# A change to a kernel

A Trainium2 kernel in Tile for eight cores. Each change is traced through the code before it is run; then its result is given, and at the end why.

## The inputs

From the reference program:

~~~python
D_MODEL = 1024
BATCH = 1
SEQ = 256
DEPTH = 2
CHUNK = 64
Q_BLOCK = 128
RMS_EPS = 1e-6
FOX_HEADS = 4
FOX_HEAD_DIM = 64
DSA_HEADS = 4
DSA_HEAD_DIM = 64
DSA_KV_RANK = 128
IDX_HEADS = 8
IDX_HEAD_DIM = 32
IDX_TOPK = 256
RWKV_HEADS = 8
RWKV_HEAD_DIM = 64
RWKV_W_LORA = 64
RWKV_A_LORA = 64
RWKV_V_LORA = 32
RWKV_G_LORA = 128
RWKV_LN_EPS = 64e-5
FOX_W = FOX_HEADS * FOX_HEAD_DIM
DSA_W = DSA_HEADS * DSA_HEAD_DIM
RWKV_W = RWKV_HEADS * RWKV_HEAD_DIM
N_BRANCH = 3
GATE_W = N_BRANCH * D_MODEL
D_FF_DENSE = 2816
N_EXPERTS = 8
TOP_K_EXPERTS = 2
D_FF_EXPERT = 3584
FOX_COLS = (FOX_W, FOX_W, FOX_W, FOX_HEADS)
DSA_COLS = (DSA_W, DSA_KV_RANK, IDX_HEADS * IDX_HEAD_DIM, IDX_HEAD_DIM, IDX_HEADS)
RWKV_COLS = (RWKV_W, RWKV_W, RWKV_W, RWKV_W_LORA, RWKV_A_LORA, RWKV_G_LORA)
FOX_IN = sum(FOX_COLS)
DSA_IN = sum(DSA_COLS)
RWKV_IN = sum(RWKV_COLS)
D_IN = FOX_IN + DSA_IN + RWKV_IN + GATE_W
kernel_name = "hybrid_fox_dsa_rwkv7_moe_trunk"
~~~

The reference program's inputs, by name, type and shape, before any split over the cores:

~~~text
x: bfloat16 [1, 256, 1024]
w_in: bfloat16 [2, 1024, 6316]
b_gate: bfloat16 [2, 3072]
g_mix: bfloat16 [2, 1024]
fox_f_bias: bfloat16 [2, 4]
dsa_kv_norm: bfloat16 [2, 128]
dsa_w_uk: bfloat16 [2, 4, 64, 128]
dsa_w_uv: bfloat16 [2, 4, 128, 64]
rwkv_mu: bfloat16 [2, 1792]
rwkv_w0: bfloat16 [2, 512]
rwkv_w_up: bfloat16 [2, 64, 512]
rwkv_a0: bfloat16 [2, 512]
rwkv_a_up: bfloat16 [2, 64, 512]
rwkv_g_up: bfloat16 [2, 128, 512]
rwkv_k_k: bfloat16 [2, 512]
rwkv_k_a: bfloat16 [2, 512]
rwkv_r_k: bfloat16 [2, 8, 64]
rwkv_ln_g: bfloat16 [2, 512]
rwkv_ln_b: bfloat16 [2, 512]
vres_down: bfloat16 [1, 1024, 32]
vres_mu: bfloat16 [1, 32]
vres_up: bfloat16 [1, 32, 512]
vres_v0: bfloat16 [1, 512]
p_fox: bfloat16 [2, 256, 1024]
p_dsa: bfloat16 [2, 256, 1024]
p_rwkv: bfloat16 [2, 512, 1024]
w_out: bfloat16 [2, 1024, 1024]
g_ffn: bfloat16 [2, 1024]
ffn_w_gate: bfloat16 [1, 1024, 2816]
ffn_w_up: bfloat16 [1, 1024, 2816]
ffn_w_down: bfloat16 [1, 2816, 1024]
router_w: bfloat16 [1, 1024, 8]
router_b: bfloat16 [1, 8]
moe_w_gate: bfloat16 [1, 8, 1024, 3584]
moe_w_up: bfloat16 [1, 8, 1024, 3584]
moe_w_down: bfloat16 [1, 8, 3584, 1024]
g_final: bfloat16 [1024]
~~~

## The kernel

This version passes the check below. Parts that the changes do not touch are left out, as marked.

~~~python
import math
import numpy as np
import concourse.bass as bass
from concourse import mybir
F32 = mybir.dt.float32
BF = mybir.dt.bfloat16
A = mybir.ActivationFunctionType
OP = mybir.AluOpType
AX = mybir.AxisListType
GROUPS = [list(range(8))]
ALL = ("core_a", "core_b", "hbm")
HD = ("core_a", "core_b")
NEG = -1.0e30
CAP = 96
def input_shard_spec():
    return {
        "x": (None, ALL, None),
        "fox_f_bias": (None, HD),
        "dsa_w_uk": (None, HD, None, None),
        "dsa_w_uv": (None, HD, None, None),
        "rwkv_w0": (None, ALL),
        "rwkv_w_up": (None, None, ALL),
# ... lines 23 to 56 left out
    chunk = np.zeros((2, 128, 256), np.float32)
# ... lines 58 to 60 left out
        chunk[b] = np.where(j[None, :] // 64 <= q[:, None] // 64, 0.0, NEG)
# ... lines 62 to 71 left out
def body(tc, ins, outs, dbg=None):
    nc = tc.nc
    out = outs[0]
    V, S, G, T = nc.vector, nc.scalar, nc.gpsimd, nc.tensor
    tab = {k: nc.inline_tensor(v, name="tab_" + k) for k, v in tables().items()}
    def dump(name, ap):
        if dbg is not None and name in dbg:
            nc.sync.dma_start(out=dbg[name][tuple(slice(None) for _ in ap.shape)], in_=ap)
    from contextlib import ExitStack
    es = ExitStack()
    pool = lambda n, b=1, **k: es.enter_context(tc.tile_pool(name=n, bufs=b, **k))
    cp = pool("const")
    wp = pool("wts")
    bp = pool("big")
    sp = pool("state")
    pp = pool("ps", 2, space=bass.MemoryType.PSUM)
    np_ = pool("norm")
    cur = [None]
    class Phase:
        tile = staticmethod(lambda *a, **k: cur[0].tile(*a, **k))
    mp = Phase
    from contextlib import contextmanager
    @contextmanager
    def phase(n):
        with tc.tile_pool(name=n, bufs=1, reuse_waits="tile") as p:
            cur[0] = p
            yield
    def bank(tag="a", dt=F32, n=512):
        return pp.tile([128, n], dt, tag="bank" + tag, name="bank" + tag, bufs={"r": 4, "p": 2, "a": 2}[tag])
    tset = {"load": None, "used": []}
    LNEXP, TANH, SILU = "natural_log_exp_and_others", "exp_and_others", "silu_and_others"
    def nosync(i, to):
        tc.add_manual_dep(i, to.name, mybir.DependencyInfo(mybir.DependencyClass.NoSync, mybir.DependencyReason.DATA), reason="table order")
    def use_set(name):
        i = S.preload_act_table_set(name).ins
        for t in tset["used"]:
            nosync(i, t)
        if tset["load"] is not None:
            nosync(i, tset["load"])
        tset["load"], tset["used"] = i, []
    def act(*a, **k):
        i = S.activation(*a, **k).ins
        nosync(i, tset["load"])
        tset["used"].append(i)
    pid = nc.sync.partition_id()
    qb = pid % 2
    hd = pid // 2
    held = [None]
    def ld(t, src):
        i = nc.sync.dma_start(out=t, in_=src).ins
        if held[0] is not None:
            nosync(i, held[0])
    @contextmanager
    def hold(h):
        t = sp.tile([1, 2], h.dtype, name="held")
        held[0] = nc.sync.dma_start(out=t[:], in_=h[0:1, 0:2]).ins
        yield
        held[0] = None
    xn = sp.tile([32, 1024], BF, tag="hn", name="xn")
    ld(xn[:], ins["x"][0])
    ident = cp.tile([128, 128], F32, name="ident")
    ld(ident[:], tab["ident"][:, :])
    identb = cp.tile([128, 128], BF, name="identb")
    V.tensor_copy(identb[:], ident[:])
    onesn = cp.tile([128, 128], F32, name="onesn")
    V.memset(onesn[:], 1.0 / 1024)
    ones1 = cp.tile([128, 256], F32, name="ones1")
    V.memset(ones1[:], 1.0)
    ones128 = cp.tile([128, 128], F32, name="ones128")
    V.memset(ones128[:], 1.0 / 128)
    eps = cp.tile([128, 4], F32, name="eps")
    for n, v in enumerate((1e-6, 1e-12, 64e-5, 1.0)):
        V.memset(eps[:, n : n + 1], v)
    gains = cp.tile([128, 5, 8], F32, name="gains")
    grow = bp.tile([40, 128], BF, name="grow", offset=2048)
# ... lines 147 to 151 left out
    V.tensor_copy(gains[:], psn[:, 0:40].rearrange("p (n k) -> p n k", n=5))
    both = lambda ap: ap.rearrange("l p c -> p l c")
    lb = bp.tile([128, 2, 256], BF, name="lb", offset=75008)
    ub = bp.tile([64, 2, 128], BF, name="ub", offset=76032)
    lf = wp.tile([128, 2, 256], F32, name="lf")
    uf = wp.tile([64, 2, 128], F32, name="uf")
    vec = [{}, {}]
    def columns(rows, width, names):
# ... lines 160 to 164 left out
        for l in range(2):
            vf = wp.tile([128, n * r // 2], F32, name="%s%d" % (names, l))
            V.tensor_copy(vf[:], psv[:, 0 : n * r].rearrange("p (c l) -> p c l", l=2)[:, :, l])
            om = wp.tile([128, n * r // 2], F32, name="%som%d" % (names, l))
            V.tensor_scalar(om[:], vf[:], -1.0, 1.0, OP.mult, OP.add)
            hf = wp.tile([128, n * r // 2], F32, name="%shf%d" % (names, l))
            V.tensor_scalar(hf[:], vf[:], 0.5, None, OP.mult)
            vec[l][names] = (vf, om, hf)
    def vectors_first():
        ld(lb[0:64, :, 0:64], both(ins["rwkv_w_up"][:, :, :]))
        ld(lb[64:128, :, 0:64], both(ins["rwkv_a_up"][:, :, :]))
        rows = bp.tile([12, 256], BF, name="vrow", offset=0)
        V.memset(rows[:], 0.0)
        mu = ins["rwkv_mu"]
        ld(rows[2:4, :], mu[:, 1536:1792])
        ld(rows[0:2, 0:192].rearrange("l (j c) -> l j c", j=3), mu[:, 0:1536].rearrange("l (j c) -> l j c", j=3)[:, :, bass.ds(pid * 64, 64)])
        for n, k in enumerate(("w0", "a0", "k_k", "k_a")):
            ld(rows[4 + 2 * n : 6 + 2 * n, 0:64], ins["rwkv_" + k][:, :])
        G.tensor_copy(lf[:, :, 0:64], lb[:, :, 0:64])
        columns(rows, 256, "a")
    def vectors_more():
        rows = bp.tile([16, 384], BF, name="vrow2", offset=1024)
        V.memset(rows[:], 0.0)
        V.memset(lb[:, :, 128:192], 0.0)
        for n, k in enumerate(("r_k", "ln_g", "ln_b")):
            src = ins["rwkv_" + k]
            ld(rows[2 * n : 2 + 2 * n, 0:64], src[:, 0, :] if k == "r_k" else src[:, :])
        ld(rows[7:8, 0:64], ins["vres_v0"][:, :])
        ld(rows[9:10, 0:32], ins["vres_mu"][:, :])
        ld(rows[10:12, 96:97], ins["fox_f_bias"][:, :])
        ld(rows[12:14, 0:128], ins["dsa_kv_norm"][:, :])
        ld(rows[14:16, :].rearrange("l (j c) -> l j c", j=3), ins["b_gate"][:, :].rearrange("l (j c) -> l j c", j=3)[:, :, bass.ds(pid * 128, 128)])
        ld(lb[:, :, 64:128], both(ins["rwkv_g_up"][:, :, :]))
        ld(lb[0:32, 1, 128:192], ins["vres_up"][0])
        ld(lb[:, :, 192:256], both(ins["dsa_w_uv"][:, 0]))
        ld(ub[:], both(ins["dsa_w_uk"][:, 0]))
        G.tensor_copy(lf[:, :, 64:256], lb[:, :, 64:256])
        G.tensor_copy(uf[:], ub[:])
        columns(rows, 384, "b")
    def weights(l, w, first):
        win = ins["w_in"][l]
        rows = lambda lo, n: win[:, bass.ds(lo, n)].rearrange("(k p) c -> p k c", p=128)
        X = 1452
        col = lambda ap: ap.unsqueeze(1)
        if not first:
            return more_weights(l, w, rows)
        wB = bp.tile([128, 8, 256], BF, name="wB", offset=54016)
        ld(wB[:], rows(X + 1536, 256))
        wRK = bp.tile([128, 8, 128], BF, name="wRK", offset=50176)
        for n in range(2):
            ld(wRK[:, :, n * 64 : n * 64 + 64], rows(X + n * 512 + pid * 64, 64))
        wVK = bp.tile([128, 8, 105], BF, name="wVK", offset=52224)
        ld(wVK[:, :, 0:64], rows(X + 1024 + pid * 64, 64))
        ld(wVK[:, :, 64:96], rows(1412, 32))
        ld(wVK[:, :, 96:97], rows(768 + hd, 1))
        ld(wVK[:, :, 97:105], rows(1444, 8))
        if l == 1:
            wV = bp.tile([128, 8, 32], BF, name="wV", offset=58112)
            ld(wV[:], ins["vres_down"][0].rearrange("(k p) c -> p k c", p=128))
            w["V"] = wV
        w["RK"], w["VK"], w["B"] = wRK, wVK, wB
    def more_weights(l, w, rows):
        wC = bp.tile([128, 8, 384], BF, name="wC", offset=58624)
        ld(wC[:], rows(1028, 384))
        wQ = bp.tile([128, 8, 256], BF, name="wQ", offset=64768)
        ld(wQ[:, :, 0:64], rows(772 + hd * 64, 64))
        for n in range(3):
            ld(wQ[:, :, n * 64 + 64 : n * 64 + 128], rows(n * 256 + hd * 64, 64))
        wG = bp.tile([128, 8, 384], BF, name="wG", offset=68864)
        for n in range(3):
            ld(wG[:, :, n * 128 : n * 128 + 128], rows(3244 + n * 1024 + pid * 128, 128))
        w["C"], w["Q"], w["G"] = wC, wQ, wG
    def late_weights(l, w):
        pr = bp.tile([128, 4, 1024], BF, name="pr", offset=76960)
        ld(pr[:], ins["p_rwkv"][l].rearrange("(x q) n -> x q n", q=4))
        pf = bp.tile([128, 4, 1024], BF, name="pf", offset=85152)
        pd = bp.tile([128, 4, 1024], BF, name="pd", offset=93344)
        for t, k in ((pf, "p_fox"), (pd, "p_dsa")):
            src = ins[k][l].rearrange("(h p q) n -> h p (q n)", h=4, q=4)
            for h in range(4):
                ld(t[h * 32 : h * 32 + 32].rearrange("p q n -> p (q n)"), src[h].unsqueeze(0).to_broadcast([2, 16, 4096]))
        w["p"] = (pf, pd, pr)
    def out_weights(l, w):
        wo = bp.tile([128, 8, 1024], BF, name="wo", offset=101536)
        ld(wo[:], ins["w_out"][l].rearrange("(k p) n -> p k n", p=128))
        w["o"] = wo
    def exchanges(parts, pat, kind, **sizes):
        with tc.collective(replica_groups=GROUPS, shared_outs=[d for d, _ in parts], sems=len(parts)) as cc:
            inc = []
            for (d, s_), sem in zip(parts, cc.sems):
                inc.append(cc.remote_dma_broadcast_einops(d, s_, remote_sem=sem, **{kind: pat}, sizes=sizes or None))
            for (d, _), sem, n in zip(parts, cc.sems, inc):
                cc.wait_inc(sem, n, acquire=[d])
    def exchange(dst, src, pat, kind, **sizes):
        exchanges([(dst, src)], pat, kind, **sizes)
    xT = sp.tile([128, 8, 32], F32, name="xT")
    epsn, eps12, epsl, one_c = (eps[:, n : n + 1] for n in range(4))
    def lnexp_rsqrt(dst, src, p, bias):
        act(dst, src, A.Ln, bias=bias[:p])
        act(dst, dst, A.Exp, scale=-0.5)
    def norm(gi, *dts):
        sq = np_.tile([128, 8, 32], F32, name="nsq")
        S.activation(sq[:], xT[:], A.Square)
        xg = np_.tile([128, 8, 32], F32, name="nxg")
        V.tensor_tensor(xg[:], xT[:], gains[:, gi, :].unsqueeze(2).to_broadcast([128, 8, 32]), OP.mult)
        s1 = np_.tile([128, 32], F32, name="ns1")
        V.tensor_reduce(out=s1[:], in_=sq[:].rearrange("p k t -> p t k"), op=OP.add, axis=AX.X)
        ps = bank()
        T.matmul(ps[:, :32], lhsT=onesn[:], rhs=s1[:], start=True, stop=True)
        ri = np_.tile([128, 32], F32, name="nri")
        lnexp_rsqrt(ri[:], ps[:, :32], 128, epsn)
        hs = []
        for dt in dts or (F32,):
            h = np_.tile([128, 8, 32], dt, name="nh" if dt == F32 else "nhb")
            V.tensor_tensor(h[:], xg[:], ri[:].unsqueeze(1).to_broadcast([128, 8, 32]), OP.mult)
            hs.append(h)
        return hs if dts else hs[0]
    def natural(hb, hn):
        psn = bank("a", BF, 1024)
        for k in range(8):
            T.transpose(psn[:32, k * 128 : k * 128 + 128], hb[:, k, :], identb[:])
        S.copy(hn[:, 0:512], psn[:32, 0:512])
        V.tensor_copy(hn[:, 512:1024], psn[:32, 512:1024])
    def hilo(hi, lo, src, eng=None):
        S.copy(hi, src)
        V.tensor_tensor(lo, src, hi, OP.subtract)
    def gather_h(h):
        hs = sp.tile([128, 2, 8, 32], BF, name="hs")
        V.tensor_copy(hs[:, 0], h[:])
        V.tensor_tensor(hs[:, 1], h[:], hs[:, 0], OP.subtract)
        both = [sp.tile([128, 8, 8, 32], BF, name="hA%d" % x) for x in range(2)]
        exchanges(
            [(both[x][:].rearrange("p r k t -> p r (k t)"), hs[:, x].rearrange("p k t -> p (k t)")) for x in range(2)],
            "R p f -> S p R f", "repeat")
        warm(hs[:, 1].rearrange("p k t -> p (k t)"), 20)
        return both
    def warm(src, n):
        ps = bank("a")
        for _ in range(n):
            T.matmul(ps[:, 0:256], lhsT=identb[:], rhs=src[:, 0:256], start=True, stop=True)
    def proj(ps, w, c0, n, h):
        for i in range(16):
            x, k = i // 8, i % 8
            T.matmul(ps, lhsT=w[:, k, c0 : c0 + n], rhs=h[x][:, :, k, :], start=(i == 0), stop=(i == 15))
    cm = {}
    def consts2():
        lv = cp.tile([128, 7, 128], BF, name="lv")
        ld(lv[:].rearrange("p l c -> p (l c)"), tab["lv"][:, :])
        lvT = cp.tile([128, 7, 128], BF, name="lvT")
        ld(lvT[:].rearrange("p l c -> p (l c)"), tab["lvT"][:, :])
        si = cp.tile([128, 256], BF, name="si")
        ld(si[:], tab["si"][:, :])
        causal = cp.tile([128, 256], BF, name="causal")
        ld(causal[:], tab["causal"][bass.ds(qb, 1)][0])
        chunk = cp.tile([128, 256], BF, name="chunk")
        ld(chunk[:], tab["chunk"][bass.ds(qb, 1)][0])
        qsel = cp.tile([128, 2], F32, name="qsel")
        ld(qsel[:], tab["qsel"][bass.ds(qb, 1)][0])
        isel = cp.tile([128, 2, 16], F32, name="isel")
        for b in range(2):
            V.tensor_scalar(isel[96:105, b, 0:9], ident[96:105, 96:105], qsel[96:105, b : b + 1], None, OP.mult)
        cm.update(isel=isel, lv=lv, lvT=lvT, si=si, causal=causal, chunk=chunk, qsel=qsel)
    def mix_layer(l, w, hA, after, mid):
        vf, om, hf = vec[l]["a"]
        vl_, oml, _ = vec[l]["b"]
        lfl, ufl = lf[:, l], uf[:, l]
        alias = {
            "AKT": "wal", "RBT": "ksq", "RKT": "kr", "Tm": "lw", "Xs": "kT",
            "yn": "iP", "mg": "cT", "m2": "cn", "mh": "fk", "ol": "qi", "ql": "z0", "pTd": "rl0", "lgd": "rl1",
            "orw": "aT", "fvT": "gl", "bgv": "bo", "vl": "rl0", "sv": "rl1", "dv": "lgf", "MR": "Lz", "U": "P",
        }
        def tl(shape, n, dt=F32):
            return mp.tile(shape, dt, tag=alias.get(n, n), name=n)
        hq = []
        for x in range(2):
            t = sp.tile([128, 4, 8, 32], BF, name="hq%d" % x)
            ld(t[:], hA[x][:, bass.ds(qb * 4, 4)])
            hq.append(t)
        after()
        c2 = lambda ps, n=256: ps[:, 0:n].rearrange("p (c t) -> p c t", c=2)
        def shift(ps, n, c):
            t1 = mp.tile([128, 256], F32, tag="pm", bufs=2, name="pm")
            G.memset(t1[:n, 0:1], 0.0)
            S.activation(t1[:n, 1:256], ps[:n, 0:255], A.Copy, scale=c[:n])
            return t1
        def mixout(dst, ps, t1, rows, c):
            lo, n = rows
            V.scalar_tensor_tensor(dst, ps[lo : lo + n, 0:256], c[lo : lo + n], t1[lo : lo + n, :], OP.mult, OP.add)
        def sigmoid(dst, src, bias):
            if bias is None:
                V.tensor_scalar(dst, src, -80.0, None, OP.max)
            else:
                V.tensor_scalar(dst, src, bias, -80.0, OP.add, OP.max)
            act(dst, dst, A.Exp, scale=-1.0)
            act(dst, dst, A.Ln, bias=one_c[: dst.shape[0]])
            act(dst, dst, A.Exp, scale=-1.0)
        psB = bank("p")
        proj(psB[:, :256], w["B"], 0, 128, hA)
        t1 = shift(psB, 128, vf[:, 1:2])
        wal = tl([128, 256], "wal")
        mixout(wal[:], psB, t1, (0, 128), om[:, 1:2])
        act(wal[0:64, :], wal[0:64, :], A.Tanh)
        psw = bank("r")
        T.matmul(psw[:64, 0:256], lhsT=lfl[0:64, 0:64], rhs=wal[0:64, :], start=True, stop=True)
# ... lines 369 to 380 left out
        t1 = shift(psA, 128, vf[:, 0:1])
# ... lines 382 to 397 left out
        P, iP = tl([64, 2, 129], "P"), tl([64, 2, 128], "iP")
# ... lines 399 to 407 left out
        AR = tl([64, 2, 2, 128], "AR")
# ... lines 409 to 428 left out
        MR = tl([128, 2, 128], "MR")
        RBT = tl([128, 2, 128], "RBT")
        AKT = tl([128, 2, 128], "AKT")
        RKT = tl([128, 2, 128], "RKT")
# ... lines 433 to 435 left out
        m = mp.tile([128, 2, 128], F32, tag="MTl", bufs=2, name="MTl1")
# ... lines 437 to 441 left out
        for n in range(2, 7):
            m = mp.tile([128, 2, 128], F32, tag="MTl", bufs=2, name="MTl%d" % n)
# ... lines 444 to 471 left out
        S.copy(BKn[:], pst[:, 0:128])
        psV = bank("p")
        proj(psV[:105, :256], w["VK"], 0, 105, hA)
        t1 = shift(psV, 64, vf[:, 6:7])
        vT = tl([64, 256], "vT") if l == 1 else sp.tile([64, 256], F32, name="vfirst")
        mixout(vT[:], psV, t1, (0, 64), om[:, 6:7])
        kidx = tl([128, 256], "kidx")
        for n in range(4):
            (S.copy if n % 2 else V.tensor_copy)(kidx[n * 32 : n * 32 + 32, :], psV[64:96, 0:256])
        fw_ = tl([128, 256], "fw")
        V.tensor_copy(fw_[96:105, :], psV[96:105, 0:256])
# ... lines 483 to 500 left out
        for c in range(2):
            T.transpose(pst[:, c * 64 : c * 64 + 64], vT[:, c * 128 : c * 128 + 128], ident[0:64, 0:64])
        S.copy(Vn[:], pst[:, 0:128].rearrange("p (c v) -> p c v", c=2))
        psG = bank("p")
        proj(psG[:, :256], w["B"], 128, 128, hA)
        t1 = shift(psG, 128, vf[:, 7:8])
        gl = tl([128, 256], "gl")
        mixout(gl[:], psG, t1, (0, 128), om[:, 7:8])
        sigmoid(gl[:], gl[:], None)
        bo = tl([64, 256], "bo")
        V.scalar_tensor_tensor(bo[:], rT[:], vl_[0:64, 0:1], k2[:], OP.mult, OP.mult)
# ... lines 512 to 521 left out
        U = tl([128, 2, 64], "U")
# ... lines 523 to 531 left out
        ST = tl([64, 64], "ST")
# ... lines 533 to 550 left out
        yn = tl([128, 2, 64], "yn")
# ... lines 552 to 564 left out
        def send(so, nm_):
            od = sp.tile([128, 4, 64], BF, name="od" + nm_)
            exchange(od[:], so[:].rearrange("p s h t -> p s (h t)"), "R (p q) S e -> S (R p) q e", "rearrange", q=4)
            return od
        def send_half(ps, nm_):
            so = sp.tile([64, 8, 2, 32], BF, name="so" + nm_)
            o3 = ps[:64, 0:128].rearrange("p (s t) -> p s t", t=32)
            for b in range(2):
                q = cm["qsel"][0:64, b : b + 1]
                hi = so[:, b * 4 : b * 4 + 4, 0, :]
                S.activation(hi, o3, A.Copy, scale=q)
                V.scalar_tensor_tensor(so[:, b * 4 : b * 4 + 4, 1, :], o3, q, hi, OP.mult, OP.subtract)
            return send(so, nm_)
        so = sp.tile([64, 8, 2, 32], BF, name="sor")
        hilo(so[:, :, 0, :], so[:, :, 1, :], orw[:].rearrange("p (s t) -> p s t", t=32))
        od_r = send(so, "r")
        qi = tl([128, 2, 128], "qi")
        ps = bank("p")
# ... lines 583 to 585 left out
        wi = tl([128, 16], "wi")
        ps = bank("a")
        for b in range(2):
            T.matmul(ps[:, 0:9], lhsT=fw_[96:105, b * 128 : b * 128 + 128], rhs=cm["isel"][96:105, b, 0:9], start=(b == 0), stop=(b == 1))
        V.tensor_copy(wi[:, 0:9], ps[:, 0:9])
        sc = tl([128, 256], "sc")
        for h in range(8):
            ps = bank("a")
            p0 = 32 * (h % 4)
            T.matmul(ps[:, 0:256], lhsT=qi[p0 : p0 + 32, h // 4, :], rhs=kidx[p0 : p0 + 32, :], start=True, stop=True)
            rl = mp.tile([128, 256], F32, tag="rl%d" % (h % 2), name="rl")
            S.activation(rl[:], ps[:, 0:256], A.Relu)
            V.scalar_tensor_tensor(sc[:], rl[:], wi[:, h + 1 : h + 2], (cm["chunk"] if h == 0 else sc)[:], OP.mult, OP.add)
        m8 = tl([128, 8], "m8")
# ... lines 600 to 603 left out
        def softmax_T(lg, nm_):
            mx, sm = tl([128, 1], "mx" + nm_), tl([128, 1], "sm" + nm_)
            V.reduce_max(mx[:], lg[:], axis=AX.X)
            V.tensor_scalar(mx[:], mx[:], -1.0, None, OP.mult)
            act(lg[:], lg[:], A.Exp, bias=mx[:], accum_out=sm[:])
            V.reciprocal(sm[:], sm[:])
            V.tensor_scalar(lg[:], lg[:], sm[:], None, OP.mult)
            ps = bank("a")
            for b in range(2):
                T.transpose(ps[:, b * 128 : b * 128 + 128], lg[:, b * 128 : b * 128 + 128], ident[:])
            pT = tl([128, 2, 128], "pT" + nm_)
            S.copy(pT[:], c2(ps))
            return pT
# ... lines 617 to 621 left out
        G.memset(fq[64:65, :], 1.0)
        cn = tl([128, 2, 128], "cn")
        cT = tl([128, 256], "cT")
        psc = bank("p")
        proj(psc[:, 0:256], w["C"], 0, 128, hA)
        cj = tl([128, 256], "cj")
        S.activation(cj[:], psc[:, 0:256], A.Square)
        ps = bank("a")
        T.matmul(ps[:, 0:256], lhsT=ones128[:], rhs=cj[:], start=True, stop=True)
        lnexp_rsqrt(cj[:], ps[:, 0:256], 128, epsn)
        V.scalar_tensor_tensor(cT[:], psc[:, 0:256], vl_[:, 6:7], cj[:], OP.mult, OP.mult)
        ps = bank("a")
# ... lines 634 to 636 left out
        ps = bank("a")
        T.matmul(ps[:, 0:128], lhsT=ufl, rhs=dq[:], start=True, stop=True)
        ql = tl([128, 128], "ql")
        S.activation(ql[:], ps[:, 0:128], A.Copy, scale=0.125)
        psl = bank("a")
        T.matmul(psl[:, 0:256], lhsT=ql[:], rhs=cT[:], start=True, stop=True)
        lg = tl([128, 256], "lgd")
        V.tensor_tensor(lg[:], psl[:, 0:256], sc[:], OP.add)
        pT = softmax_T(lg, "d")
# ... lines 646 to 648 left out
        ol = tl([128, 128], "ol")
        S.copy(ol[:], pso[:, 0:128])
        ps = bank("a")
# ... lines 652 to 655 left out
        fk = tl([65, 256], "fk")
        S.copy(fk[0:64, :], psk[0:64, 0:256])
        fvT = tl([128, 256], "fvT")
        S.copy(fvT[64:128, :], psk[64:128, 0:256])
        z0, z1 = (tl([128, 256], "z%d" % n)[96:97, :] for n in range(2))
        V.tensor_scalar(z0, fw_[96:97, :], vl_[96:97, 5:6], None, OP.add)
        V.scalar_tensor_tensor(z1, z0, -1.0, z0, OP.mult, OP.max)
        act(z1, z1, A.Exp, scale=-1.0)
        act(z1, z1, A.Ln, bias=one_c[96:97])
        V.tensor_scalar(z0, z0, 0.0, None, OP.min)
        V.tensor_tensor(z1, z1, z0, OP.subtract)
        V.tensor_tensor_scan(fk[64:65, :], ones1[96:97, :], z1, 0.0, OP.mult, OP.add)
# ... lines 668 to 672 left out
        psl = bank("a")
# ... lines 674 to 686 left out
        gTs = sp.tile([128, 3, 8, 32], F32, name="gTs")
        exchange(gTs[:], gs[:], "R p b (S t) -> S p b R t", "rearrange")
        mid()
        mg = tl([128, 8, 32], "mg")
        v5 = lambda ps: ps[:].rearrange("p (k h t) -> p k h t", k=8, h=2)
        for n, (od, p, br) in enumerate(((od_f, w["p"][0], 0), (od_d, w["p"][1], 1), (od_r, w["p"][2], 2))):
# ... lines 693 to 697 left out
            for x in range(2):
                first = n == 0 and x == 0
                m2 = mg if first else mp.tile([128, 8, 32], F32, tag=("cn", "kidx")[x], name="m2")
# ... lines 701 to 703 left out
        mh = tl([128, 8, 2, 32], "mh", BF)
        V.tensor_copy(mh[:, :, 0], mg[:])
        V.tensor_tensor(mh[:, :, 1], mg[:], mh[:, :, 0], OP.subtract)
        ps = bank("a")
# ... lines 708 to 713 left out
    def ffn_weights():
        fg = bp.tile([128, 8, 352], BF, name="fg", offset=32768)
        ld(fg[:], ins["ffn_w_gate"][0].rearrange("(k p) c -> p k c", p=128))
        fu = bp.tile([128, 8, 352], BF, name="fu", offset=38400)
        ld(fu[:], ins["ffn_w_up"][0].rearrange("(k p) c -> p k c", p=128))
        fd = bp.tile([128, 3, 1024], BF, name="fd", offset=44032)
        ld(fd[:, 0:2, :], ins["ffn_w_down"][0, 0:256, :].rearrange("(k p) n -> p k n", p=128))
        ld(fd[0:96, 2, :], ins["ffn_w_down"][0, 256:352, :])
        return fg, fu, fd
    def reduce_to_x(y, dt):
        yr = [mp.tile([128, 8, 4, 32], dt, name="yr%d" % n) for n in range(2)]
        exchanges([(yr[n][:], y[n][:]) for n in range(2)], "R p k (S t) -> S p R k t", "rearrange")
        for n in range(2):
            ys = mp.tile([128, 128], F32, name="ys%d" % n)
            V.tensor_reduce(out=ys[:], in_=yr[n][:].rearrange("p r k t -> p (k t) r"), op=OP.add, axis=AX.X)
            xh = xT[:, n * 4 : n * 4 + 4]
            V.tensor_tensor(xh, xh, ys[:].rearrange("p (k t) -> p k t", k=4), OP.add)
    def dense(fw, hA):
        fg, fu, fd = fw
        ah = mp.tile([128, 3, 2, 256], BF, name="ah")
        for b in range(3):
            n = 128 if b < 2 else 96
            pg, pu = bank("r"), bank("r")
            proj(pg[:n, :256], fg, b * 128, n, hA)
            proj(pu[:n, :256], fu, b * 128, n, hA)
            th = mp.tile([128, 256], F32, name="th")
            act(th[:n], pg[:n, :256], A.Tanh, scale=0.5)
            V.scalar_tensor_tensor(th[:n], th[:n], 1.0, pg[:n, :256], OP.add, OP.mult)
            V.scalar_tensor_tensor(th[:n], th[:n], 0.5, pu[:n, :256], OP.mult, OP.mult)
            hilo(ah[:n, b, 0, :], ah[:n, b, 1, :], th[:n])
        y = [mp.tile([128, 4, 256], F32, name="y%d" % n) for n in range(2)]
        for ob in range(8):
            ps = bank("p" if ob % 2 else "a")
            for i in range(6):
                b, x = i // 2, i % 2
                n = 128 if b < 2 else 96
                T.matmul(ps[:, :256], lhsT=fd[:n, b, ob * 128 : ob * 128 + 128], rhs=ah[:n, b, x, :], start=(i == 0), stop=(i == 5))
            (S.copy if ob % 2 else V.tensor_copy)(y[ob // 4][:, ob % 4, :], ps[:, :256])
        reduce_to_x(y, F32)
        dump("x2_0", xT[:])
    def moe():
        rwb = cp.tile([128, 8, 8], BF, name="rwb")
        ld(rwb[:], ins["router_w"][0].rearrange("(k p) e -> p k e", p=128))
        rwf = cp.tile([128, 8, 8], F32, name="rwf")
        G.tensor_copy(rwf[:], rwb[:])
        rbb = cp.tile([32, 8], BF, name="rbb")
        ld(rbb[:], ins["router_b"][0, :].partition_broadcast(32))
        iota = cp.tile([128, CAP], F32, name="iota")
        G.iota(iota[:], [[1, CAP]], base=0, channel_multiplier=0, allow_small_or_imprecise_dtypes=True)
        su = cp.tile([128, 128], F32, name="su")
        ld(su[:], tab["su"][:, :])
        hb, h = norm(3, BF, F32)
        hn = sp.tile([32, 1024], BF, name="hn")
        natural(hb, hn)
        hN = sp.tile([128, 2, 1024], BF, name="hN")
        exchange(hN[:], hn[:], "R (p i) f -> S (R p) i f", "repeat", i=2)
        ps = bank()
        for k in range(8):
            T.matmul(ps[:32, 0:8], lhsT=h[:, k, :], rhs=rwf[:, k, :], start=(k == 0), stop=(k == 7))
        lg = mp.tile([32, 8], F32, name="rlg")
        V.tensor_tensor(lg[:], ps[:32, 0:8], rbb[:], OP.add)
        mv = mp.tile([32, 8], F32, name="rmv")
        mi = mp.tile([32, 8], mybir.dt.uint32, name="rmi")
        V.max_with_indices(mv[:], mi[:], lg[:])
        mf = mp.tile([32, 2], F32, name="rmf")
        V.tensor_copy(mf[:], mi[:, 0:2])
        dd = mp.tile([32, 4], F32, name="rdd")
# ... lines 781 to 786 left out
        gsend = sp.tile([32, 8], F32, name="gsend")
        g1 = mp.tile([32, 8], F32, name="rg1")
# ... lines 789 to 792 left out
        ge = sp.tile([128, 2, 1], F32, name="ge")
# ... lines 794 to 797 left out
        mz = mp.tile([128, 3], F32, name="mz")
        V.memset(mz[:], 0.0)
        V.tensor_scalar(mz[:, 1:3], ge, 0.0, None, OP.is_gt)
        ps = bank()
        T.matmul(ps[:, 0:2], lhsT=su[:], rhs=mz[:, 1:3], start=True, stop=False)
        T.matmul(ps[:, 0:2], lhsT=ones1[:, 0:128], rhs=mz[:, 0:2], start=False, stop=True)
        pos = mp.tile([128, 2], F32, name="pos")
        V.tensor_scalar(pos[:], mz[:, 1:3], -1.0e6, 1.0e6, OP.mult, OP.add)
        V.tensor_tensor(pos[:], pos[:], ps[:, 0:2], OP.add)
        Pm = mp.tile([128, 2, CAP], BF, name="Pm")
        Pg = mp.tile([128, 2, CAP], BF, name="Pg")
# ... lines 809 to 814 left out
        PgT = mp.tile([CAP, 256], BF, name="PgT")
        S.copy(PgT[:], psp[:CAP, 0:256])
        hc = mp.tile([128, 8, CAP], BF, name="hc")
# ... lines 818 to 824 left out
        aw = mp.tile([128, 28, CAP], BF, name="aw")
        for c7 in range(7):
            wg, wu = moe_w["g"][c7], moe_w["u"][c7]
            for f in range(0, 4, 2):
# ... lines 829 to 833 left out
                si_ = mp.tile([128, 2 * CAP], F32, name="silu")
# ... lines 835 to 837 left out
        py = [bank('p'), bank('p')]
# ... lines 839 to 843 left out
        yc = mp.tile([CAP, 1024], BF, name="yc")
        V.tensor_copy(yc[:, 0:512], py[0][:CAP, :])
        S.copy(yc[:, 512:1024], py[1][:CAP, :])
        yT = mp.tile([128, 8, 256], BF, name="yT")
# ... lines 848 to 852 left out
        yr = mp.tile([128, 8, 8, 32], BF, name="yrb")
        exchange(yr[:], yT[:], "R p k (S t) -> S p R k t", "rearrange")
        ps = bank("p")
# ... lines 856 to 861 left out
    def moe_weights(n, first=()):
        for _ in range(n):
            i = slot[0]
            slot[0] += 1
            k, c = chunks[i]
            cs = slice(c * 512, c * 512 + 512)
            shape = [128, 4, 1024] if k == "d" else [128, 8, 512]
            t = bp.tile(shape, BF, name="mw%d" % i, offset=8192 * (i % 14))
            if k == "d":
                src = ins["moe_w_down"][0, 0, cs, :].rearrange("(f p) n -> p f n", p=128)
            else:
                src = ins["moe_w_gate" if k == "g" else "moe_w_up"][0, 0, :, cs].rearrange("(k p) c -> p k c", p=128)
            ld(t[:], src)
            moe_w[k].append(t)
    def final():
        (hb,) = norm(4, BF)
        hn = sp.tile([32, 1024], BF, tag="hn", name="on")
        natural(hb, hn)
        oN = sp.tile([128, 2, 1024], BF, tag="hN", name="oN")
        exchange(oN[:], hn[:], "R (p i) f -> S (R p) i f", "repeat", i=2)
        nc.sync.dma_start(out=out[0].rearrange("(q i) f -> q i f", i=2), in_=oN[:])
# ... lines 883 to 887 left out
    h0 = norm(0)
    w = [{}, {}]
    vectors_first()
    weights(0, w[0], True)
    hA = gather_h(h0)
    use_set(TANH)
    with hold(hA[1][:, 0, 0, :]):
        vectors_more()
        consts2()
        weights(0, w[0], False)
    fws = []
    def after0():
        late_weights(0, w[0])
        out_weights(0, w[0])
        fws.append(ffn_weights())
    def mid0():
        weights(1, w[1], True)
        weights(1, w[1], False)
    def after1():
        with hold(hA[1][:, 0, 0, :]):
            out_weights(1, w[1])
            moe_weights(4)
    with phase("mix0"):
        mix_layer(0, w[0], hA, after0, mid0)
    hA = gather_h(norm(2))
# ... lines 913 to 918 left out
    hA = gather_h(norm(1))
    use_set(TANH)
    with phase("mix1"):
        mix_layer(1, w[1], hA, after1, lambda: moe_weights(8))
    with phase("moe"):
        moe()
    use_set(LNEXP)
    final()
    es.close()
def kernel(tc, ins, outs):
    body(tc, ins, outs)
~~~

## The check

Each version is built for the chip and then run in the instruction-level simulator with its race detector on. The run must end, and the outputs must be finite and agree with the reference within bounds. A version can fail by a data race, a semaphore race, a deadlock, NaN or inf, wrong values, a read of memory that it has not written, or a refusal by the build. The simulator fills memory that was never written with NaN and refuses most reads of bytes that still belong to an earlier tile. Tile gives a tile its slot at its first write; tiles of one tag take their slots in the order in which the code first writes them, while other ready work may be reordered; a deadlock over slots is found when the kernel is built.

## Change 1, to the kernel above

~~~diff
--- before.py
+++ after.py
@@ -127,7 +127,7 @@
         held[0] = nc.sync.dma_start(out=t[:], in_=h[0:1, 0:2]).ins
         yield
         held[0] = None
-    xn = sp.tile([32, 1024], BF, tag="hn", name="xn")
+    xn = bp.tile([32, 1024], BF, name="xn", offset=4096)
     ld(xn[:], ins["x"][0])
     ident = cp.tile([128, 128], F32, name="ident")
     ld(ident[:], tab["ident"][:, :])
@@ -151,8 +151,8 @@
     T.transpose(psn[:, 0:40], grow[:], identb[0:40, 0:40])
     V.tensor_copy(gains[:], psn[:, 0:40].rearrange("p (n k) -> p n k", n=5))
     both = lambda ap: ap.rearrange("l p c -> p l c")
-    lb = bp.tile([128, 2, 256], BF, name="lb", offset=75008)
-    ub = bp.tile([64, 2, 128], BF, name="ub", offset=76032)
+    lb = bp.tile([128, 2, 256], BF, name="lb", offset=75648)
+    ub = bp.tile([64, 2, 128], BF, name="ub", offset=76672)
     lf = wp.tile([128, 2, 256], F32, name="lf")
     uf = wp.tile([64, 2, 128], F32, name="uf")
     vec = [{}, {}]
@@ -173,9 +173,10 @@
     def vectors_first():
         ld(lb[0:64, :, 0:64], both(ins["rwkv_w_up"][:, :, :]))
         ld(lb[64:128, :, 0:64], both(ins["rwkv_a_up"][:, :, :]))
-        rows = bp.tile([12, 256], BF, name="vrow", offset=0)
+        rows = bp.tile([14, 256], BF, name="vrow", offset=0)
         V.memset(rows[:], 0.0)
         mu = ins["rwkv_mu"]
+        ld(rows[12:14, 0:128], ins["dsa_kv_norm"][:, :])
         ld(rows[2:4, :], mu[:, 1536:1792])
         ld(rows[0:2, 0:192].rearrange("l (j c) -> l j c", j=3), mu[:, 0:1536].rearrange("l (j c) -> l j c", j=3)[:, :, bass.ds(pid * 64, 64)])
         for n, k in enumerate(("w0", "a0", "k_k", "k_a")):
@@ -191,8 +192,7 @@
             ld(rows[2 * n : 2 + 2 * n, 0:64], src[:, 0, :] if k == "r_k" else src[:, :])
         ld(rows[7:8, 0:64], ins["vres_v0"][:, :])
         ld(rows[9:10, 0:32], ins["vres_mu"][:, :])
-        ld(rows[10:12, 96:97], ins["fox_f_bias"][:, :])
-        ld(rows[12:14, 0:128], ins["dsa_kv_norm"][:, :])
+        ld(rows[10:12, 64:65], ins["fox_f_bias"][:, :])
         ld(rows[14:16, :].rearrange("l (j c) -> l j c", j=3), ins["b_gate"][:, :].rearrange("l (j c) -> l j c", j=3)[:, :, bass.ds(pid * 128, 128)])
         ld(lb[:, :, 64:128], both(ins["rwkv_g_up"][:, :, :]))
         ld(lb[0:32, 1, 128:192], ins["vres_up"][0])
@@ -210,42 +210,47 @@
             return more_weights(l, w, rows)
         wB = bp.tile([128, 8, 256], BF, name="wB", offset=54016)
         ld(wB[:], rows(X + 1536, 256))
+        wC = bp.tile([128, 8, 424], BF, name="wC", offset=58624)
+        ld(wC[:], rows(1028, 424))
+        wK = bp.tile([128, 8, 4, 32], BF, name="wK", offset=77184)
+        G.tensor_copy(wK[:], wC[:, :, 384:416].unsqueeze(2).to_broadcast([128, 8, 4, 32]))
+        w["B"], w["C"], w["K"] = wB, wC, wK
+    def more_weights(l, w, rows):
+        X = 1452
         wRK = bp.tile([128, 8, 128], BF, name="wRK", offset=50176)
         for n in range(2):
             ld(wRK[:, :, n * 64 : n * 64 + 64], rows(X + n * 512 + pid * 64, 64))
-        wVK = bp.tile([128, 8, 105], BF, name="wVK", offset=52224)
+        wVK = bp.tile([128, 8, 65], BF, name="wVK", offset=52224)
         ld(wVK[:, :, 0:64], rows(X + 1024 + pid * 64, 64))
-        ld(wVK[:, :, 64:96], rows(1412, 32))
-        ld(wVK[:, :, 96:97], rows(768 + hd, 1))
-        ld(wVK[:, :, 97:105], rows(1444, 8))
+        ld(wVK[:, :, 64:65], rows(768 + hd, 1))
+        w["RK"], w["VK"] = wRK, wVK
         if l == 1:
             wV = bp.tile([128, 8, 32], BF, name="wV", offset=58112)
             ld(wV[:], ins["vres_down"][0].rearrange("(k p) c -> p k c", p=128))
             w["V"] = wV
-        w["RK"], w["VK"], w["B"] = wRK, wVK, wB
-    def more_weights(l, w, rows):
-        wC = bp.tile([128, 8, 384], BF, name="wC", offset=58624)
-        ld(wC[:], rows(1028, 384))
-        wQ = bp.tile([128, 8, 256], BF, name="wQ", offset=64768)
+    def rest_weights(l, w):
+        win = ins["w_in"][l]
+        rows = lambda lo, n: win[:, bass.ds(lo, n)].rearrange("(k p) c -> p k c", p=128)
+        wQ = bp.tile([128, 8, 256], BF, name="wQ", offset=65408)
         ld(wQ[:, :, 0:64], rows(772 + hd * 64, 64))
         for n in range(3):
             ld(wQ[:, :, n * 64 + 64 : n * 64 + 128], rows(n * 256 + hd * 64, 64))
-        wG = bp.tile([128, 8, 384], BF, name="wG", offset=68864)
+        wG = bp.tile([128, 8, 384], BF, name="wG", offset=69504)
         for n in range(3):
             ld(wG[:, :, n * 128 : n * 128 + 128], rows(3244 + n * 1024 + pid * 128, 128))
-        w["C"], w["Q"], w["G"] = wC, wQ, wG
+        w["Q"], w["G"] = wQ, wG
     def late_weights(l, w):
-        pr = bp.tile([128, 4, 1024], BF, name="pr", offset=76960)
+        pr = bp.tile([128, 4, 1024], BF, name="pr", offset=79232)
         ld(pr[:], ins["p_rwkv"][l].rearrange("(x q) n -> x q n", q=4))
-        pf = bp.tile([128, 4, 1024], BF, name="pf", offset=85152)
-        pd = bp.tile([128, 4, 1024], BF, name="pd", offset=93344)
+        pf = bp.tile([128, 4, 1024], BF, name="pf", offset=87424)
+        pd = bp.tile([128, 4, 1024], BF, name="pd", offset=95616)
         for t, k in ((pf, "p_fox"), (pd, "p_dsa")):
             src = ins[k][l].rearrange("(h p q) n -> h p (q n)", h=4, q=4)
             for h in range(4):
                 ld(t[h * 32 : h * 32 + 32].rearrange("p q n -> p (q n)"), src[h].unsqueeze(0).to_broadcast([2, 16, 4096]))
         w["p"] = (pf, pd, pr)
     def out_weights(l, w):
-        wo = bp.tile([128, 8, 1024], BF, name="wo", offset=101536)
+        wo = bp.tile([128, 8, 1024], BF, name="wo", offset=103808)
         ld(wo[:], ins["w_out"][l].rearrange("(k p) n -> p k n", p=128))
         w["o"] = wo
     def exchanges(parts, pat, kind, **sizes):
@@ -288,7 +293,7 @@
     def hilo(hi, lo, src, eng=None):
         S.copy(hi, src)
         V.tensor_tensor(lo, src, hi, OP.subtract)
-    def gather_h(h):
+    def gather_h(h, w=None, gain=None):
         hs = sp.tile([128, 2, 8, 32], BF, name="hs")
         V.tensor_copy(hs[:, 0], h[:])
         V.tensor_tensor(hs[:, 1], h[:], hs[:, 0], OP.subtract)
@@ -296,8 +301,31 @@
         exchanges(
             [(both[x][:].rearrange("p r k t -> p r (k t)"), hs[:, x].rearrange("p k t -> p (k t)")) for x in range(2)],
             "R p f -> S p R f", "repeat")
-        warm(hs[:, 1].rearrange("p k t -> p (k t)"), 20)
-        return both
+        if w is None:
+            warm(hs[:, 1].rearrange("p k t -> p (k t)"), 20)
+            return both
+        sh = sp.tile([128, 5, 32], F32, name="sh")
+        G.memset(sh[:, 4, :], 0.0)
+        wB, wC, wK = w["B"], w["C"], w["K"]
+        ps = bank("p")
+        cols = (lambda k: wC[:, k, 0:128], lambda k: wB[:, k, 0:128], lambda k: wB[:, k, 128:256], lambda k: wK[:, k].rearrange("p r c -> p (r c)"), lambda k: wC[:, k, 416:424])
+        for n, f in enumerate(cols):
+            m = 8 if n == 4 else 128
+            for i in range(16):
+                x, k = i // 8, i % 8
+                T.matmul(ps[:m, n * 32 : n * 32 + 32], lhsT=f(k), rhs=hs[:, x, k, :], start=(i == 0), stop=(i == 15))
+        sq = np_.tile([128, 32], F32, name="csq")
+        S.activation(sq[:], ps[:, 0:32], A.Square)
+        V.tensor_copy(sh[:, 0:2], ps[:, 32:96].rearrange("p (n t) -> p n t", n=2))
+        V.tensor_copy(sh[:, 3, :], ps[:, 96:128])
+        V.tensor_copy(sh[0:8, 4, :], ps[0:8, 128:160])
+        ps2 = bank("a")
+        T.matmul(ps2[:, 0:32], lhsT=ones128[:], rhs=sq[:], start=True, stop=True)
+        lnexp_rsqrt(sq[:], ps2[:, 0:32], 128, epsn)
+        V.scalar_tensor_tensor(sh[:, 2, :], ps[:, 0:32], gain, sq[:], OP.mult, OP.mult)
+        shA = sp.tile([128, 5, 8, 32], F32, name="shA")
+        exchange(shA[:], sh[:], "R p b t -> S p b R t", "repeat")
+        return both, shA
     def warm(src, n):
         ps = bank("a")
         for _ in range(n):
@@ -320,17 +348,16 @@
         ld(chunk[:], tab["chunk"][bass.ds(qb, 1)][0])
         qsel = cp.tile([128, 2], F32, name="qsel")
         ld(qsel[:], tab["qsel"][bass.ds(qb, 1)][0])
-        isel = cp.tile([128, 2, 16], F32, name="isel")
+        isel = cp.tile([8, 2, 8], F32, name="isel")
         for b in range(2):
-            V.tensor_scalar(isel[96:105, b, 0:9], ident[96:105, 96:105], qsel[96:105, b : b + 1], None, OP.mult)
+            V.tensor_scalar(isel[:, b, :], ident[0:8, 0:8], qsel[0:8, b : b + 1], None, OP.mult)
         cm.update(isel=isel, lv=lv, lvT=lvT, si=si, causal=causal, chunk=chunk, qsel=qsel)
-    def mix_layer(l, w, hA, after, mid):
+    def mix_layer(l, w, hA, shA, after, mid):
         vf, om, hf = vec[l]["a"]
-        vl_, oml, _ = vec[l]["b"]
         lfl, ufl = lf[:, l], uf[:, l]
         alias = {
             "AKT": "wal", "RBT": "ksq", "RKT": "kr", "Tm": "lw", "Xs": "kT",
-            "yn": "iP", "mg": "cT", "m2": "cn", "mh": "fk", "ol": "qi", "ql": "z0", "pTd": "rl0", "lgd": "rl1",
+            "yn": "iP", "mg": "rl0", "m2": "cn", "mh": "fk", "ol": "qi", "ql": "z0", "pTd": "rl0", "lgd": "rl1",
             "orw": "aT", "fvT": "gl", "bgv": "bo", "vl": "rl0", "sv": "rl1", "dv": "lgf", "MR": "Lz", "U": "P",
         }
         def tl(shape, n, dt=F32):
@@ -338,9 +365,12 @@
         hq = []
         for x in range(2):
             t = sp.tile([128, 4, 8, 32], BF, name="hq%d" % x)
-            ld(t[:], hA[x][:, bass.ds(qb * 4, 4)])
+            held[0] = nc.sync.dma_start(out=t[:], in_=hA[x][:, bass.ds(qb * 4, 4)]).ins
             hq.append(t)
         after()
+        held[0] = None
+        vl_, oml, _ = vec[l]["b"]
+        shw, shg, cT, kidx, wiT = (shA[:, n].rearrange("p r t -> p (r t)") for n in range(5))
         c2 = lambda ps, n=256: ps[:, 0:n].rearrange("p (c t) -> p c t", c=2)
         def shift(ps, n, c):
             t1 = mp.tile([128, 256], F32, tag="pm", bufs=2, name="pm")
@@ -358,11 +388,9 @@
             act(dst, dst, A.Exp, scale=-1.0)
             act(dst, dst, A.Ln, bias=one_c[: dst.shape[0]])
             act(dst, dst, A.Exp, scale=-1.0)
-        psB = bank("p")
-        proj(psB[:, :256], w["B"], 0, 128, hA)
-        t1 = shift(psB, 128, vf[:, 1:2])
+        t1 = shift(shw, 128, vf[:, 1:2])
         wal = tl([128, 256], "wal")
-        mixout(wal[:], psB, t1, (0, 128), om[:, 1:2])
+        mixout(wal[:], shw, t1, (0, 128), om[:, 1:2])
         act(wal[0:64, :], wal[0:64, :], A.Tanh)
         psw = bank("r")
         T.matmul(psw[:64, 0:256], lhsT=lfl[0:64, 0:64], rhs=wal[0:64, :], start=True, stop=True)
@@ -471,10 +499,12 @@
         T.transpose(pst[:, 64:128], Kt[:, 0, :], ident[0:64, 0:64])
         S.copy(BKn[:], pst[:, 0:128])
         psV = bank("p")
-        proj(psV[:105, :256], w["VK"], 0, 105, hA)
-        t1 = shift(psV, 64, vf[:, 6:7])
+        proj(psV[:65, :256], w["VK"], 0, 65, hA)
+        z0, z1 = (tl([128, 256], "z%d" % n)[64:65, :] for n in range(2))
+        V.tensor_scalar(z0, psV[64:65, 0:256], vl_[64:65, 5:6], None, OP.add)
+        t1 = shift(psV, 64, vf[:, 7:8])
         vT = tl([64, 256], "vT") if l == 1 else sp.tile([64, 256], F32, name="vfirst")
-        mixout(vT[:], psV, t1, (0, 64), om[:, 6:7])
+        mixout(vT[:], psV, t1, (0, 64), om[:, 7:8])
         kidx = tl([128, 256], "kidx")
         for n in range(4):
             (S.copy if n % 2 else V.tensor_copy)(kidx[n * 32 : n * 32 + 32, :], psV[64:96, 0:256])
@@ -501,11 +531,9 @@
         for c in range(2):
             T.transpose(pst[:, c * 64 : c * 64 + 64], vT[:, c * 128 : c * 128 + 128], ident[0:64, 0:64])
         S.copy(Vn[:], pst[:, 0:128].rearrange("p (c v) -> p c v", c=2))
-        psG = bank("p")
-        proj(psG[:, :256], w["B"], 128, 128, hA)
-        t1 = shift(psG, 128, vf[:, 7:8])
+        t1 = shift(shg, 128, vf[:, 8:9])
         gl = tl([128, 256], "gl")
-        mixout(gl[:], psG, t1, (0, 128), om[:, 7:8])
+        mixout(gl[:], shg, t1, (0, 128), om[:, 8:9])
         sigmoid(gl[:], gl[:], None)
         bo = tl([64, 256], "bo")
         V.scalar_tensor_tensor(bo[:], rT[:], vl_[0:64, 0:1], k2[:], OP.mult, OP.mult)
@@ -586,8 +614,8 @@
         wi = tl([128, 16], "wi")
         ps = bank("a")
         for b in range(2):
-            T.matmul(ps[:, 0:9], lhsT=fw_[96:105, b * 128 : b * 128 + 128], rhs=cm["isel"][96:105, b, 0:9], start=(b == 0), stop=(b == 1))
-        V.tensor_copy(wi[:, 0:9], ps[:, 0:9])
+            T.matmul(ps[:, 0:8], lhsT=wiT[0:8, b * 128 : b * 128 + 128], rhs=cm["isel"][:, b, :], start=(b == 0), stop=(b == 1))
+        V.tensor_copy(wi[:, 0:8], ps[:, 0:8])
         sc = tl([128, 256], "sc")
         for h in range(8):
             ps = bank("a")
@@ -595,7 +623,7 @@
             T.matmul(ps[:, 0:256], lhsT=qi[p0 : p0 + 32, h // 4, :], rhs=kidx[p0 : p0 + 32, :], start=True, stop=True)
             rl = mp.tile([128, 256], F32, tag="rl%d" % (h % 2), name="rl")
             S.activation(rl[:], ps[:, 0:256], A.Relu)
-            V.scalar_tensor_tensor(sc[:], rl[:], wi[:, h + 1 : h + 2], (cm["chunk"] if h == 0 else sc)[:], OP.mult, OP.add)
+            V.scalar_tensor_tensor(sc[:], rl[:], wi[:, h : h + 1], (cm["chunk"] if h == 0 else sc)[:], OP.mult, OP.add)
         m8 = tl([128, 8], "m8")
         for r in range(8):
             V.max(m8[:], sc[:])
@@ -621,15 +649,6 @@
         V.tensor_scalar(fq[0:64, :], psf[64:128, 0:128], 0.125, None, OP.mult)
         G.memset(fq[64:65, :], 1.0)
         cn = tl([128, 2, 128], "cn")
-        cT = tl([128, 256], "cT")
-        psc = bank("p")
-        proj(psc[:, 0:256], w["C"], 0, 128, hA)
-        cj = tl([128, 256], "cj")
-        S.activation(cj[:], psc[:, 0:256], A.Square)
-        ps = bank("a")
-        T.matmul(ps[:, 0:256], lhsT=ones128[:], rhs=cj[:], start=True, stop=True)
-        lnexp_rsqrt(cj[:], ps[:, 0:256], 128, epsn)
-        V.scalar_tensor_tensor(cT[:], psc[:, 0:256], vl_[:, 6:7], cj[:], OP.mult, OP.mult)
         ps = bank("a")
         for b in range(2):
             T.transpose(ps[:, b * 128 : b * 128 + 128], cT[:, b * 128 : b * 128 + 128], ident[:])
@@ -639,7 +658,7 @@
         ql = tl([128, 128], "ql")
         S.activation(ql[:], ps[:, 0:128], A.Copy, scale=0.125)
         psl = bank("a")
-        T.matmul(psl[:, 0:256], lhsT=ql[:], rhs=cT[:], start=True, stop=True)
+        T.matmul(psl[:, 0:256], lhsT=ql[:], rhs=cT, start=True, stop=True)
         lg = tl([128, 256], "lgd")
         V.tensor_tensor(lg[:], psl[:, 0:256], sc[:], OP.add)
         pT = softmax_T(lg, "d")
@@ -657,14 +676,12 @@
         S.copy(fk[0:64, :], psk[0:64, 0:256])
         fvT = tl([128, 256], "fvT")
         S.copy(fvT[64:128, :], psk[64:128, 0:256])
-        z0, z1 = (tl([128, 256], "z%d" % n)[96:97, :] for n in range(2))
-        V.tensor_scalar(z0, fw_[96:97, :], vl_[96:97, 5:6], None, OP.add)
         V.scalar_tensor_tensor(z1, z0, -1.0, z0, OP.mult, OP.max)
         act(z1, z1, A.Exp, scale=-1.0)
-        act(z1, z1, A.Ln, bias=one_c[96:97])
+        act(z1, z1, A.Ln, bias=one_c[64:65])
         V.tensor_scalar(z0, z0, 0.0, None, OP.min)
         V.tensor_tensor(z1, z1, z0, OP.subtract)
-        V.tensor_tensor_scan(fk[64:65, :], ones1[96:97, :], z1, 0.0, OP.mult, OP.add)
+        V.tensor_tensor_scan(fk[64:65, :], ones1[64:65, :], z1, 0.0, OP.mult, OP.add)
         fv = tl([128, 2, 64], "fv")
         psv = bank("a")
         for b in range(2):
@@ -697,7 +714,7 @@
             g = gTs[:, br]
             for x in range(2):
                 first = n == 0 and x == 0
-                m2 = mg if first else mp.tile([128, 8, 32], F32, tag=("cn", "kidx")[x], name="m2")
+                m2 = mg if first else mp.tile([128, 8, 32], F32, tag=("cn", "lgf")[x], name="m2")
                 V.tensor_tensor(m2[:], v5(ps)[:, :, x, :], g, OP.mult)
                 if not first:
                     V.tensor_tensor(mg[:], mg[:], m2[:], OP.add)
@@ -752,20 +769,20 @@
         reduce_to_x(y, F32)
         dump("x2_0", xT[:])
     def moe():
-        rwb = cp.tile([128, 8, 8], BF, name="rwb")
+        rwb = mp.tile([128, 8, 8], BF, name="rwb")
         ld(rwb[:], ins["router_w"][0].rearrange("(k p) e -> p k e", p=128))
-        rwf = cp.tile([128, 8, 8], F32, name="rwf")
+        rwf = mp.tile([128, 8, 8], F32, name="rwf")
         G.tensor_copy(rwf[:], rwb[:])
-        rbb = cp.tile([32, 8], BF, name="rbb")
+        rbb = mp.tile([32, 8], BF, name="rbb")
         ld(rbb[:], ins["router_b"][0, :].partition_broadcast(32))
-        iota = cp.tile([128, CAP], F32, name="iota")
+        iota = mp.tile([128, CAP], F32, name="iota")
         G.iota(iota[:], [[1, CAP]], base=0, channel_multiplier=0, allow_small_or_imprecise_dtypes=True)
-        su = cp.tile([128, 128], F32, name="su")
+        su = mp.tile([128, 128], F32, name="su")
         ld(su[:], tab["su"][:, :])
         hb, h = norm(3, BF, F32)
-        hn = sp.tile([32, 1024], BF, name="hn")
+        hn = mp.tile([32, 1024], BF, name="hn")
         natural(hb, hn)
-        hN = sp.tile([128, 2, 1024], BF, name="hN")
+        hN = mp.tile([128, 2, 1024], BF, name="hN")
         exchange(hN[:], hn[:], "R (p i) f -> S (R p) i f", "repeat", i=2)
         ps = bank()
         for k in range(8):
@@ -875,9 +892,9 @@
             moe_w[k].append(t)
     def final():
         (hb,) = norm(4, BF)
-        hn = sp.tile([32, 1024], BF, tag="hn", name="on")
+        hn = mp.tile([32, 1024], BF, tag="hn", name="on")
         natural(hb, hn)
-        oN = sp.tile([128, 2, 1024], BF, tag="hN", name="oN")
+        oN = mp.tile([128, 2, 1024], BF, tag="hN", name="oN")
         exchange(oN[:], hn[:], "R (p i) f -> S (R p) i f", "repeat", i=2)
         nc.sync.dma_start(out=out[0].rearrange("(q i) f -> q i f", i=2), in_=oN[:])
     psx = bank("a", BF, 1024)
@@ -887,28 +904,29 @@
     use_set(LNEXP)
     h0 = norm(0)
     w = [{}, {}]
+    weights(0, w[0], True)
     vectors_first()
-    weights(0, w[0], True)
-    hA = gather_h(h0)
+    weights(0, w[0], False)
+    gain = lambda l: vec[l]["a"][0][:, 6:7]
+    hA, shA = gather_h(h0, w[0], gain(0))
     use_set(TANH)
-    with hold(hA[1][:, 0, 0, :]):
-        vectors_more()
-        consts2()
-        weights(0, w[0], False)
     fws = []
     def after0():
+        consts2()
+        vectors_more()
+        rest_weights(0, w[0])
         late_weights(0, w[0])
         out_weights(0, w[0])
         fws.append(ffn_weights())
     def mid0():
         weights(1, w[1], True)
         weights(1, w[1], False)
+        rest_weights(1, w[1])
     def after1():
-        with hold(hA[1][:, 0, 0, :]):
-            out_weights(1, w[1])
-            moe_weights(4)
+        out_weights(1, w[1])
+        moe_weights(4)
     with phase("mix0"):
-        mix_layer(0, w[0], hA, after0, mid0)
+        mix_layer(0, w[0], hA, shA, after0, mid0)
     hA = gather_h(norm(2))
     use_set(TANH)
     with hold(hA[1][:, 0, 0, :]):
@@ -916,14 +934,14 @@
     with phase("dense"):
         dense(fws[0], hA)
     use_set(LNEXP)
-    hA = gather_h(norm(1))
+    hA, shA = gather_h(norm(1), w[1], gain(1))
     use_set(TANH)
     with phase("mix1"):
-        mix_layer(1, w[1], hA, after1, lambda: moe_weights(8))
+        mix_layer(1, w[1], hA, shA, after1, lambda: moe_weights(8))
     with phase("moe"):
         moe()
-    use_set(LNEXP)
-    final()
+        use_set(LNEXP)
+        final()
     es.close()
 def kernel(tc, ins, outs):
     body(tc, ins, outs)
~~~

### Trace

1. The hunks, in order.
   - xn moves to `bp` at 4096.
   - lb and ub move to 75648 and 76672.
   - vrow grows to 14 rows, with dsa_kv_norm at 12:14. vrow2 loses that load, and fox_f_bias moves to column 64.
   - `weights` now loads wB, a 424-column wC and a replicated wK. wVK shrinks from 105 to 65 columns. `rest_weights` takes wQ and wG, and the later offsets shift.
   - `gather_h` projects the shared columns for 32 tokens, normalises the first group of them and exchanges sh into shA [128, 5, 8, 32].
   - isel becomes [8, 2, 8].
   - `mix_layer` takes shA and binds shw, shg, cT, kidx and wiT. The wal and gl projections use it.
   - psV becomes 65 rows, and z0 is first written there.
   - wi has 8 columns, the cT projection goes, and mg and m2 change tags.
   - The moe and final tiles move to the phase pool, and the calls at the end are reordered.

2. Fixed offsets in `bp`. wC is 8·424·2 = 6784 bytes, so 58624 to 65408. wQ takes 4096 to 69504, wG 6144 to 75648, lb 1024 to 76672, ub 512 to 77184 and wK 2048 to 79232. pr, pf and pd take 8192 each, to 87424, 95616 and 103808, and wo ends at 120192. Each start equals the previous end. xn covers 4096 to 6144, clear of grow at 2048 (256 bytes), vrow at 0 (512) and vrow2 at 1024 (768). `bp` grows by 2272 bytes. sh and shA add 640 + 5120 to `sp`, while hn and hN leave it with 2048 + 4096. Net growth is small.

3. Do the vector columns still match? In "a" there are now 7 row pairs and two 128-wide pieces, so the columns are 0 to 6 and then 7 to 13. The norm gain, pair 6 piece 0, is column 6, as in `vec[l]["a"][0][:, 6:7]`. Old columns 6 and 7 (piece 1 of pairs 0 and 1) become 7 and 8, as the diff writes them. In "b" the pair count stays 8, so column 5 still holds the fox bias, now at partition 64, which `vl_[64:65, 5:6]` reads. The body of `columns` is partly left out; the printed slices agree with this layout.

4. The new `gather_h` arithmetic. Five groups of 16 matmuls write columns 0:32 to 128:160 of one "p" bank, 160 fp32 or 640 bytes. Does a later `start` spoil an earlier group? The Trainium skill says it clears the written-bits of the bank over the written quadrants, not the data. Each group finishes its 16 matmuls before the next starts, so finished sums stay. Group 4 writes rows 0:8, and `ps[0:8, 128:160]` reads just those. `G.memset(sh[:, 4, :], 0.0)` covers the other rows of block 4, and blocks 0 to 3 are fully written. wK is filled by GpSimd from SBUF, which is legal. The gain exists because `vectors_first()` runs before `gather_h`.

5. Does vl_ exist in time? It is bound after `after()`, and `after0` calls `vectors_more()`; consts2 also runs there, so cm is filled. wiT at rows 0:8 and isel at rows 0:8 share start partition 0, and `wi[:, h : h + 1]` matches 8 columns. These places hold.

6. Slot order for z0 and ql: the alias gives "ql" the tag "z0", with bufs=1. z0 is now first written at psV, so ql waits until the last read of z0, which the code writes after ql: `V.tensor_tensor(z1, z1, z0, OP.subtract)`. Does that chain need ql? It reads z0, z1 and one_c, and writes z0 in place and z1, which has its own tag; the act calls add only an order after the table load. Nothing in it reads ql, psl or lg. Ready work may go ahead of the blocked ql, so no cycle of dependencies is seen. This remains only a small risk of a refusal over slots.

7. psV and its readers. The new writer is `proj(psV[:65, :256], w["VK"], 0, 65, hA)`: 16 matmuls with lhsT of 65 columns, so output rows 0 to 64. The z0 read at row 64 and the vT read at rows 0:64 are covered.

8. The lines after it in the same hunk are unchanged context: `kidx = tl([128, 256], "kidx")`, then `for n in range(4):` with `kidx[n * 32 : n * 32 + 32, :], psV[64:96, 0:256]`. At n = 0 VectorE copies psV rows 64 to 95 into kidx rows 0:32; n = 1, 2 and 3 read the same rows. Only row 64 of those has been written, with the forget gate. Rows 65 to 95, 256 columns, have no writer under this tile. Before the change the 105 columns of wVK filled them.

9. Could the bank hold something usable there? psV is a fresh tile of tag "bankp" with two slots. On rows 65 to 95 the bytes either belong to an earlier "p" tile, such as the 128-row `gather_h` bank, or were never written. The Trainium skill says a matmul sets written-bits on the inactive partitions of a written quadrant but leaves their data untouched, so they receive no value. The simulator refuses the former, and the latter hold its NaN fill.

10. The next lines repeat it: `V.tensor_copy(fw_[96:105, :], psV[96:105, 0:256])` lies outside the hunks and so remains. It reads rows 96 to 104, in a quadrant that the 65-row matmul does not touch.

11. Is the kidx copy at least dead? No: it rebinds the name from the shA view. `rhs=kidx[p0 : p0 + 32, :]` for the index scores then takes this tile, so the correct block 3 of shA is lost. Even without a check on the read, the scores would be wrong.

12. Remaining places: `final` now runs inside phase "moe", so mp is still open for hn and oN, with matching tags. m2's second tag, "lgf", and mg's "rl0" follow earlier tiles in code order. Left-out parts of moe are not judged.

13. Ranking. The read of psV rows 65 to 95 occurs in layer 0 on every core and every schedule, and comes before the index scores it would corrupt. The slot order of step 6 is only possible, and its chain is independent. The forecast is a refused or unwritten read at the kidx copy.

Verdict before the run: it reads memory that it has not written, or goes out of bounds (chance of passing: 2 in 100).

### Result

The version read memory that it had not written, or went out of bounds.

~~~text
concourse.bass_interp.WorkerFailure: Worker process crashed during simulation: 1 (exit code 1), 2 (exit code 1), 4 (exit code 1), 5 (exit code 1)
Worker 1 raised RuntimeError: Attempt to read data for psum tensor bankp_607 (id: 30) accessed memory that's potentially conflicting with
- bankp_221 (line 100, id: 5)
(The other workers' errors are in this exception's `raised`, and on stderr.)
~~~

## Why change 1 failed

Another version passed the same check. Against the failing version:

~~~diff
--- before.py
+++ after.py
@@ -505,11 +505,6 @@
         t1 = shift(psV, 64, vf[:, 7:8])
         vT = tl([64, 256], "vT") if l == 1 else sp.tile([64, 256], F32, name="vfirst")
         mixout(vT[:], psV, t1, (0, 64), om[:, 7:8])
-        kidx = tl([128, 256], "kidx")
-        for n in range(4):
-            (S.copy if n % 2 else V.tensor_copy)(kidx[n * 32 : n * 32 + 32, :], psV[64:96, 0:256])
-        fw_ = tl([128, 256], "fw")
-        V.tensor_copy(fw_[96:105, :], psV[96:105, 0:256])
         if l == 1:
             psv = bank("p")
             proj(psv[:32, :256], w["V"], 0, 32, hA)
~~~

The Change 1 hunk shrinks the projection to `proj(psV[:65, :256], w["VK"], 0, 65, hA)`, so this psV tile gets rows 0 to 64 only. The unchanged lines after it still copy `psV[64:96, 0:256]` four times into kidx and `psV[96:105, 0:256]` into fw_. Rows 65 to 104, 40 of them, have no writer under this tile. "bankp" has two slots, so a fresh tile's unwritten rows can still hold bytes of an earlier one. The message says so: bankp_607 is read where bankp_221 may conflict. The repair removes no PSUM reads but those two of psV, so bankp_607 is psV; the message names neither which of the two reads failed nor which bank call made bankp_221.

The deciding rule is the check's own: the simulator refuses most reads of bytes that still belong to an earlier tile. In the original kernel the 105-column wVK filled these rows.

The repair deletes the kidx loop and the fw_ copy. That is a cure: the name kidx again means block 3 of shA, and no printed line reads fw_ afterwards.

On a chip (not run) the fault remains. The Trainium skill says nothing resets PSUM data and that inactive partitions keep old contents, so kidx would carry stale values into the index scores. How far that shifts the output depends partly on left-out lines.

The trace in hindsight. The forecast was right. Steps 7 and 8 decided it, by setting the 65 written rows against the reads of 64 to 95; step 10 added rows 96 to 104. The offsets in step 2, ending at 120192 with growth of 2272 bytes, recount correctly, as do 640 and 5120 for sh and shA. Step 3 rested partly on the left-out body of `columns`. Step 13 named the kidx copy as the failing read; the message does not tell it from the fw_ copy. The slot doubt of step 6 is settled: the passing version keeps z0 and ql on one tag and builds. The lost kidx of step 11 is absent from the passing version, which deletes the rebinding.

To carry over. When a change narrows a projection into a PSUM tile, compare every later slice of that tile with the new row count, unchanged context lines included. Also check that no leftover assignment rebinds a name now taken from elsewhere.
